# A change to a kernel

A Trainium2 kernel in Tile. Each change is traced through the code before it is run; then its result is given, and at the end why.

## The inputs

From the reference program:

~~~python
D_MODEL = 1024
BATCH = 1
SEQ = 256
DEPTH = 1
HEAD_DIM = 64
HEADS_DIFF = 4
HEADS_MOBA = 8
N_HEADS_TOTAL = HEADS_DIFF + HEADS_MOBA
DIFF_WIDTH = HEADS_DIFF * 2 * HEAD_DIM
MOBA_WIDTH = HEADS_MOBA * HEAD_DIM
MIX_WIDTH = DIFF_WIDTH + MOBA_WIDTH
IN_PROJ_WIDTH = 3 * MIX_WIDTH
DIFF_Q_BLOCK = 128
MOBA_BLOCK = 256
MOBA_TOPK = 3
MOBA_Q_CHUNK = 16
NUM_BUCKETS = 32
MAX_DISTANCE = 2048
N_GROUPS = 4
EXPERTS_PER_GROUP = 8
N_EXPERTS = N_GROUPS * EXPERTS_PER_GROUP
EXPERTS_PER_TOKEN = 2
EXPERT_HIDDEN = 256
DISPATCH_CHUNK = 256
RMS_EPS = 1e-6
NEG_INF = -1e30
DEPTH_2 = 2
N_MIXERS = 2
NORM_EPS = 1e-6
D_RNN = 128 * round(4 * D_MODEL / (3 * 128))
LRU_BLOCKS = 16
LRU_BLOCK = D_RNN // LRU_BLOCKS
LRU_C = 8.0
CONV_WIDTH = 4
FOX_HEADS = 16
FOX_HEAD_DIM = D_MODEL // FOX_HEADS
QUERY_BLOCK = 128
PEER_HEADS = 8
PEER_KEYS = 128
PEER_EXPERTS = PEER_KEYS * PEER_KEYS
PEER_TOPK = 16
PEER_QDIM = 256
PEER_HALF = PEER_QDIM // 2
TOKEN_CHUNK = 128
def setup_inputs(seed=0):
    out = dict(first_inputs(seed))
    for name, value in second_inputs(seed + 1).items():
        if name != "x":
            out[name + "_2"] = value
    return out
def setup_inputs(seed=0):
    import zlib
    import numpy as np
    out = dict(_drawn_inputs(seed))
    spreads = {}
    factors = {'lambda_q1': 8.0,
     'moba_q_g': 3.332,
     'moba_k_g': 3.183,
     'l0_mix_norm_g_2': 2.948,
     'l0_lru_conv_b_2': 3.394,
     'l0_lru_ra_b_2': 8.0,
     'l0_lru_ri_b_2': 8.0,
     'l0_ffn_norm_g_2': 4.503,
     'l0_ffn_mod_b_2': 5.556,
     'l1_mix_norm_g_2': 8.0,
     'l1_mix_mod_b_2': 8.0,
     'l1_fox_f_b_2': 2.713,
     'l1_fox_q_norm_g_2': 8.0,
     'l1_fox_k_norm_g_2': 8.0,
     'l1_ffn_norm_g_2': 4.882,
     'l1_ffn_mod_b_2': 6.735}
    for name, (base, spread) in spreads.items():
        noise = np.random.default_rng([zlib.crc32(name.encode()), seed]).standard_normal(out[name].shape)
        drawn = base * np.exp(spread * noise) if base else spread * noise
        out[name] = __import__('jax').numpy.asarray(drawn.astype(out[name].dtype))
    for name, factor in factors.items():
        out[name] = (out[name] * factor).astype(out[name].dtype)
    return out
~~~

## The kernel

This version passes the check below. Parts that the changes do not touch are left out, as marked.

~~~python
import math
from contextlib import ExitStack
import concourse.bass as bass
import concourse.tile as tile
from concourse import mybir
F32 = mybir.dt.float32
F32R = mybir.dt.float32r
BF16 = mybir.dt.bfloat16
I32 = mybir.dt.int32
U32 = mybir.dt.uint32
AF = mybir.ActivationFunctionType
ALU = mybir.AluOpType
AX = mybir.AxisListType
PSUM = bass.MemoryType.PSUM
DRAM = bass.MemoryType.DRAM
P = 128
T = 256
D = 1024
# ... lines 19 to 29 left out
class Kern:
    def __init__(self, ctx, tc, io):
        self.ctx, self.tc, self.nc, self.io = ctx, tc, tc.nc, io
        nc = self.nc
        self.cp = ctx.enter_context(tc.tile_pool(name="cp", bufs=1))
        self.sp = ctx.enter_context(tc.tile_pool(name="sp", bufs=2))
        self.pt = ctx.enter_context(tc.tile_pool(name="pt", bufs=2, space=PSUM))
        self.dp = ctx.enter_context(tc.tile_pool(name="dp", bufs=1, space=DRAM))
# ... lines 38 to 41 left out
    def consts(self):
        nc, cp = self.nc, self.cp
        tmp = ExitStack()
        jp = self.pool(tmp, "jp").tile([P, P], I32, name="jp")
# ... lines 46 to 56 left out
        tmp.close()
    def pool(self, ctx, name, bufs=1, **kw):
        return ctx.enter_context(self.tc.tile_pool(name=name, bufs=bufs, reuse_waits="tile", **kw))
# ... lines 60 to 70 left out
    def split(self, hi, lo, x):
        self.nc.scalar.activation(hi, x, AF.Copy)
        self.nc.vector.tensor_sub(lo, x, hi.bitcast(F32))
# ... lines 74 to 78 left out
    def rsqrt(self, *a):
        for _ in self.rsqrt_steps(*a):
            pass
    def rsqrt_steps(self, out, ss, scale, eps):
# ... lines 83 to 90 left out
        nc.vector.tensor_scalar(t.bitcast(I32), v.bitcast(I32), 1, None, op0=ALU.arith_shift_right)
        nc.vector.tensor_scalar(y.bitcast(I32), t.bitcast(I32), -1.0, float(0x5f3759df), op0=ALU.mult, op1=ALU.add)
# ... lines 93 to 104 left out
    def norm_T(self, scale, bias=None, parts=True, h=None, ws=None):
# ... lines 106 to 111 left out
        if ws is not None:
            ws.first(2)
# ... lines 114 to 117 left out
        nc.scalar.activation(xp[0], self.x[0].rearrange("t (p k) -> t k p", k=8), AF.Copy, scale=rs[:, 0:1])
# ... lines 119 to 121 left out
        hi = lo = None
        if parts:
            hi = self.hp.tile([P, 8, T], F32R, tag="hi", name="hi")
            lo = self.hp.tile([P, 8, T], F32R, tag="lo", name="lo")
        def part(k2):
            self.split(hi[:, 2 * k2:2 * k2 + 2], lo[:, 2 * k2:2 * k2 + 2], h[:, 2 * k2:2 * k2 + 2])
        for k2 in range(4):
# ... lines 129 to 145 left out
            if ws is not None and k2 % 2 == 0:
                ws.low()
        if parts:
            part(3)
        return h, hi, lo, xp
# ... lines 151 to 154 left out
class Stream:
    def __init__(self, K, srcs, ahead=3, raw=3, count=None):
        self.K, self.srcs, self.ahead, self.done, self.out = K, srcs, ahead, 0, {}
        self.raw, self.loaded, self.count = raw, [], count or 2 * len(srcs)
    def load(self, upto):
        while len(self.loaded) < min(upto, len(self.srcs)):
# ... lines 161 to 168 left out
    def parts(self, x):
        t = self.K.wp.tile([P, 2, 1024], F32R, tag="w", name="ws")
        return tuple(t[:x.shape[0], i, :x.shape[1] * x.shape[2]].rearrange("p (a b) -> p a b", a=x.shape[1]) for i in range(2))
    def prep(self, upto):
        while self.done < min(upto, self.count):
# ... lines 174 to 177 left out
            self.K.split(*self.out[j], x)
            self.done += 1
    def first(self, n):
        self.lows = []
        for j in range(n):
            x = self.half(j)
            self.out[j] = self.parts(x)
            self.K.nc.scalar.activation(self.out[j][0], x, AF.Copy)
            self.lows.append(x)
            self.done += 1
    def low(self):
        if self.lows:
            j = self.done - len(self.lows)
            hi, lo = self.out[j]
            self.K.nc.vector.tensor_sub(lo, self.lows.pop(0), hi.bitcast(F32))
# ... lines 193 to 195 left out
def attend(K, aw, S, units):
    nc = K.nc
    def unit(halves, t, diff, finish):
        nk = P * (t + 1)
        Pr = aw.tile([P, 2, 256], F32, tag="Pr", name="Pr", bufs=3)
        sm = aw.tile([P, 2], F32, tag="sme", name="sme", bufs=3)
# ... lines 202 to 204 left out
        def biased(r):
            Sb[r] = aw.tile([P, 256], F32, tag="Sb", name="Sb", bufs=2)
            mx[r] = aw.tile([P, 1], F32, tag="mx", name="mx", bufs=4)
            nc.vector.tensor_tensor_reduce(out=Sb[r][:, :nk], in0=S[r][:, :nk], in1=halves[r][2], scale=-1.0, scalar=-NEG,
                                           op0=ALU.add, op1=ALU.min, accum_out=mx[r])
        def exps(r):
            nc.scalar.activation(Pr[:, r, :nk], Sb[r][:, :nk], AF.Exp, bias=mx[r], scale=-1.0, accum_out=sm[:, r:r + 1])
# ... lines 212 to 222 left out
        nc.vector.reciprocal(rc, sm)
# ... lines 224 to 228 left out
        else:
            nc.scalar.activation(Pr[:, 0, :nk], Pr[:, 0, :nk], AF.Copy, scale=rc[:, 0:1])
# ... lines 231 to 238 left out
        PT = aw.tile([P, 2, 2, P], F32, tag="PT", name="PT", bufs=2)
        nc.scalar.activation(PT[:, :nr, :t + 1], tr[:, :nr, :t + 1], AF.Copy)
        yield
        yield from finish(PT)
    todo, live = list(units), []
    while todo or live:
        for new in (1, 0):
# ... lines 246 to 248 left out
            if new and todo:
                live.append(unit(*todo.pop(0)))
                next(live[-1])
            yield
def steps(g, n=1):
    for _ in range(n):
        next(g, None)
def project(K, acc, ws, y, n):
    for i in range(n):
        w = ws.get(i)
        for t in range(2):
            for h in range(2):
                K.mm3(acc[t][h], y(i, slice(t * P, (t + 1) * P)), [z[:, 0, h * 512:(h + 1) * 512] for z in w], i == 0, i == n - 1)
            yield
def finish_rows(go, done, pr, s0, s1):
    n = 0
    while done[0] < 40:
# ... lines 266 to 268 left out
        while n < to:
            steps(pr)
            n += 1
    for _ in pr:
        pass
def residual(K, acc, gate):
    nc = K.nc
    for t in range(2):
        for h in range(2):
            xs = K.x[t][:, h * 512:(h + 1) * 512]
            if gate is None:
                nc.vector.tensor_add(xs, acc[t][h], xs)
            else:
                g = K.raw(512)
                nc.vector.tensor_mul(g, acc[t][h], gate[:, h * 512:(h + 1) * 512])
                (nc.gpsimd if t else nc.vector).tensor_tensor(out=xs, in0=g, in1=xs, op=ALU.add)
def block1_attention(K):
    nc, io, sp, cp, tc = K.nc, K.io, K.sp, K.cp, K.tc
    with ExitStack() as ctx:
# ... lines 288 to 291 left out
        ws = Stream(K, [view(w_in, c * 512 + 4 * k4 * W, [[8 * W, P], [W, 4], [1, 512]]) for c, _, _ in order for k4 in range(2)])
        g1 = K.col(io["norm1_g"], "g1")
        ws.load(2)
# ... lines 295 to 312 left out
        ja = tmp[:, 384:512].bitcast(I32)
        nc.gpsimd.iota(ja, pattern=[[1, P]], base=-127, channel_multiplier=1)
        anti = tmp[:, 512:640]
        _, hi, lo, _ = K.norm_T(g1, ws=ws)
# ... lines 317 to 319 left out
        def tables():
# ... lines 321 to 352 left out
            tb0 = [K.raw(1536).rearrange("p (a b) -> p a b", a=6) for _ in range(2)]
# ... lines 354 to 357 left out
            for j in range(6):
                pf = K.pt.tile([P, 512], F32, tag="tr", name="pf")
                nc.tensor.matmul(pf, anti, tb0[j // 3][:, 2 * (j % 3):2 * (j % 3) + 2, :], start=True, stop=True)
                nc.scalar.activation(tb.rearrange("p a b -> p (a b)")[:, 512 * j:512 * j + 512], pf, AF.Copy)
# ... lines 362 to 365 left out
        def post(ps, name, gi, pool):
            if gi is None:
                nc.scalar.activation(vv[name][0], ps[0], AF.Copy)
# ... lines 369 to 383 left out
            for t in range(2):
                qn = aw.tile([P, 8, 64], F32, tag=f"qn{t}", name="qn", bufs=1)
# ... lines 386 to 389 left out
            for t in range(2):
                tr = pool.tile([P, 4, P], F32, tag="acc", name="qtr")
# ... lines 392 to 394 left out
                if t == 0:
                    nc.scalar.activation(o, tr, AF.Copy, scale=gq[:, gi:gi + 1])
# ... lines 397 to 399 left out
        def chunk(i, pool, hook):
            ps = [pool.tile([P, 512], F32, tag="acc", name="acc") for _ in range(2)]
            for j in range(4):
                w = ws.get(4 * i + j)
                for t in range(2):
                    for k in range(2):
                        kk = 2 * j + k
                        K.mm3(ps[t], (hi[:, kk, t * P:(t + 1) * P], lo[:, kk, t * P:(t + 1) * P]),
# ... lines 408 to 411 left out
        with ExitStack() as c1:
            acc = K.pool(c1, "acc1", 4, space=PSUM)
# ... lines 414 to 418 left out
            for i in range(3):
                nxt = chunk(i, acc, early)
                for g in (pend,):
                    for _ in g:
# ... lines 423 to 425 left out
        for g in (pend, tabs):
            for _ in g:
# ... lines 428 to 430 left out
        mixT = lambda c, q: (mhi[:, c, q], (mlo if c < 4 else hi)[:, c, q])
        yd = {}
        def diff_done(c, t):
            def f(PT):
# ... lines 435 to 440 left out
                nc.scalar.activation(yd[t][:, c, :], o, AF.Copy)
# ... lines 442 to 460 left out
                nc.scalar.activation(mhi[:, 0:4, q], tr, AF.Copy, scale=gsub)
                nc.vector.scalar_tensor_tensor(mlo[:, :, q], tr, gsub, mhi[:, 0:4, q].bitcast(F32), op0=ALU.mult, op1=ALU.subtract)
            return f
        def moba_done(c, t):
            def f(PT):
# ... lines 466 to 472 left out
                K.split(*mixT(4 + c, slice(t * P, (t + 1) * P)), o)
# ... lines 474 to 489 left out
        with ExitStack() as c2:
# ... lines 491 to 497 left out
            for i in range(3, 6):
                nxt = chunk(i, accB, late)
                for _ in pend:
# ... lines 501 to 503 left out
            for _ in pend:
# ... lines 505 to 507 left out
        while done[0] < 26:
            go(1)
        ps3 = K.pool(ctx, "ps3", space=PSUM)
        acc = [[ps3.tile([P, 512], F32, tag=f"op{t}{h}", name="op") for h in range(2)] for t in range(2)]
        finish_rows(go, done, project(K, acc, wo, mixT, 8), 28, 34)
        residual(K, acc, None)
CAP = 32
def block1_moe(K):
    nc, io, sp, tc = K.nc, K.io, K.sp, K.tc
    with ExitStack() as ctx:
        mp = ctx.enter_context(tc.tile_pool(name="mp", bufs=1, reuse_waits="tile"))
        mw = ctx.enter_context(tc.tile_pool(name="mw", bufs=2, reuse_waits="tile"))
        pm = ctx.enter_context(tc.tile_pool(name="pm", bufs=2, space=PSUM, reuse_waits="tile"))
# ... lines 521 to 532 left out
        _, _, _, xp = K.norm_T(g2, parts=False, h=h)
# ... lines 534 to 537 left out
        xs_ = K.hp.tile([P, 2, 8, P], F32, tag="hi", name="xs")
# ... lines 539 to 543 left out
        pl = pm.tile([P, 512], F32, tag="sm", name="pl", bufs=1)
# ... lines 545 to 547 left out
        nc.scalar.activation(LT, pl[:36, :T], AF.Copy)
# ... lines 549 to 596 left out
        pp = pm.tile([P, 2, 32], F32, tag="sm", name="pp", bufs=1)
# ... lines 598 to 606 left out
        slot = mp.tile([P, 2, 2], F32, name="slot")
        nc.vector.scalar_tensor_tensor(slot, ef, float(CAP), pos, op0=ALU.mult, op1=ALU.add)
        nc.vector.scalar_tensor_tensor(slot, over, 1e6, slot, op0=ALU.mult, op1=ALU.add)
        po = pm.tile([P, 512], F32, tag="sm", name="po", bufs=1)
# ... lines 611 to 613 left out
        nov = mp.tile([1, 1], I32, name="nov")
# ... lines 615 to 617 left out
        for g in range(4):
            nc.vector.tensor_scalar(sg[:, g], slot, -256.0 * g, None, op0=ALU.add)
        def build_oh(g):
            o = mp.tile([P, 2, 256], F32, name=f"OH{g}", tag="OH", bufs=2)
# ... lines 622 to 627 left out
        def gather_part(g, o, k):
            if k == 0:
                XG[g] = mp.tile([P, 2, 8, P], F32, name=f"XG{g}", tag="XG", bufs=3)
# ... lines 631 to 634 left out
            for kk in range(2):
                dst, src, gain = XG[g][:, :, k + kk, :], ps[:, kk, :].rearrange("p (a b) -> p a b", a=2), g2[:, k + kk:k + kk + 1]
                if k % 4:
                    nc.scalar.activation(dst, src, AF.Copy, scale=gain)
# ... lines 639 to 644 left out
        for i, src in enumerate((slot, wt)):
# ... lines 646 to 649 left out
            nc.scalar.activation(SW[:, i].rearrange("p c (a b) -> p c a b", a=2), ps, AF.Copy)
        YS, CW = {}, {}
        def expert_in(i):
            W = {}
# ... lines 654 to 670 left out
            CW[i] = mw.tile([P, T], F32, tag="cw", name="cw", bufs=4)
# ... lines 672 to 674 left out
        def expert_out(i, W, hid):
# ... lines 676 to 679 left out
            nc.scalar.activation(hT, ps, AF.Copy)
            YS[i] = XG[i // 2][:, i % 2].rearrange("p a b -> p (a b)")
            for h_ in range(2):
# ... lines 683 to 688 left out
                if h_:
                    nc.scalar.activation(YS[i][:, 512:], y, AF.Copy)
                else:
                    nc.vector.tensor_copy(YS[i][:, :512], y)
        def combine(i):
            for t in range(2):
                for h_ in range(2):
                    ps = pm.tile([P, 512], F32, tag="sm" if h_ else "cb", name="cb", bufs=1)
# ... lines 697 to 717 left out
        with tc.If(n > 0):
# ... lines 719 to 724 left out
            for e in range(32):
                W = [K.load(view(io[m], e * D * 256, [[2048, P], [256, 8], [1, 256]]), 2048) for m in ("w_gate", "w_up")]
                wd = K.load(view(io["w_down"], e * D * 256, [[2048, P], [D, 2], [1, D]]), 2048)
                for t in range(2):
# ... lines 729 to 742 left out
                    nc.scalar.activation(hT, ps, AF.Copy)
# ... lines 744 to 751 left out
    K.c = K.col(io["c_2"], "c")
    nc.scalar.activation(K.c, K.c, AF.Silu)
def mod_steps(K, ctx, name, banks, ahead=2):
    nc, io = K.nc, K.io
    w, b = io[name + "_mod_w_2"], io[name + "_mod_b_2"]
    acc = K.pool(ctx, "md_" + name).tile([P, 768], F32, name="macc")
# ... lines 758 to 760 left out
    for j in range(4):
        for o, at, n in ((0, 512 * j, 512), (512, 2 * D + 256 * j, 256)):
            nc.gpsimd.dma_start(acc[32 * j:32 * j + 32, o:o + n], view(b, at, [[0, 32], [1, n]]))
    srcs = [view(w, k * 3 * D, [[24 * D, P], [1, 2 * D]]) for k in range(8)]
    srcs += [view(w, k * 3 * D + 2 * D, [[24 * D, P], [3 * D, 2], [1, D]]) for k in range(0, 8, 2)]
    def run():
        pieces = []
        for i in range(len(srcs)):
            while len(pieces) < min(i + 1 + ahead, len(srcs)):
# ... lines 770 to 776 left out
            if i % 8 == 7 or i == len(srcs) - 1:
                o, n, to = (0, 512, 0) if i < 8 else (512, 256, 2 * D)
                nc.vector.tensor_add(acc[:, o:o + n], banks[i // 8][:, :n], acc[:, o:o + n])
                nc.gpsimd.dma_start(view(d, to, [[n, 4], [1, n]]), acc[0:P:32, o:o + n])
# ... lines 781 to 793 left out
AH, SL = 3, 9
# ... lines 795 to 797 left out
def lru(K):
    nc, io, sp, tc = K.nc, K.io, K.sp, K.tc
    with ExitStack() as ctx:
# ... lines 801 to 803 left out
        W = 2 * RN
# ... lines 805 to 811 left out
        ws = Stream(K, srcs, ahead=AH, raw=2, count=2 * len(srcs) - 1)
        ws.load(2)
# ... lines 814 to 820 left out
        _, hi, lo, _ = K.norm_T(sA, sB, ws=ws)
# ... lines 822 to 843 left out
        acc, lg, rows_in, outs, ready = [], [], [0], [0], {}
# ... lines 845 to 848 left out
        def chunk(i, pool, hooks):
            ps = [pool.tile([P, CH], F32, tag="acc", name="lacc", bufs=4) for _ in range(2)]
            for j in range(4):
                w = ws.get(first["x", i] + j)
                for k in range(2):
                    for t in range(2):
                        kk = 2 * j + k
                        K.mm3(ps[t], (hi[:, kk, t * P:(t + 1) * P], lo[:, kk, t * P:(t + 1) * P]),
# ... lines 857 to 859 left out
            nc.scalar.activation(rows[:, 0], ps[0], AF.Copy)
            nc.vector.tensor_copy(rows[:, 1], ps[1])
            return rows
        def chunk_T(i, pool, hooks):
            n = min(2, RN // P - 2 * i)
            ps = pool.tile([P, 2, T], F32, tag="acc", name="gacc", bufs=2 if acc else 4)
            for m in range(n):
                w = ws.get(first["g", i] + m)
                for k in range(8):
                    K.mm3(ps[:, m, :], [z[:, k, :] for z in w], (hi[:, k, :], lo[:, k, :]), k == 0, k == 7)
# ... lines 870 to 879 left out
        def post_x(rows, c):
# ... lines 881 to 921 left out
            a2 = lw.tile([LB, 4, T], F32, tag="a2", name="a2", bufs=1)
# ... lines 923 to 939 left out
            for _ in range(1):
                yield
            rows_in[0] += 4 * LB
        def post_g(ps, i):
            n = ps.shape[1]
            y = lw.tile([P, 2, T], F32, tag="gel", name="gel", bufs=3)[:, :n]
            nc.scalar.activation(y, ps, AF.Gelu)
            yield
            while rows_in[0] < (2 * i + n) * P:
# ... lines 949 to 951 left out
            h, l = (lw.tile([P, 2, T], F32R, tag="y" + r, name="y" + r, bufs=3)[:, :n] for r in ("hi", "lo"))
            nc.scalar.activation(h, y, AF.Copy)
# ... lines 954 to 958 left out
        def out(n=1):
            while acc and n and outs[0] in ready:
# ... lines 961 to 963 left out
                for t in range(2):
                    for q in range(2):
                        K.mm3(acc[t][q], (h[:, t * P:(t + 1) * P], l[:, t * P:(t + 1) * P]),
# ... lines 967 to 977 left out
        with ExitStack() as c1:
# ... lines 979 to 987 left out
        ws.ahead = 2
        pl = K.pool(ctx, "pl2", space=PSUM)
        acc += [[pl.tile([P, 512], F32, tag=f"op{t}{h}", name="op") for h in range(2)] for t in range(2)]
# ... lines 991 to 993 left out
        while hooks:
# ... lines 995 to 997 left out
        residual(K, acc, gate)
# ... lines 999 to 1009 left out
def fox(K):
    nc, io, sp, tc = K.nc, K.io, K.sp, K.tc
    W = 4 * D + 16
    H, E = 16, 64
    with ExitStack() as ctx:
        K.stream(ctx, 9)
        fp = K.pool(ctx, "fp")
# ... lines 1017 to 1019 left out
        ws = Stream(K, [view(w_in, c * 512 + 4 * k4 * W + (16 if c > 5 else 0), [[8 * W, P], [W, 4], [1, 512]])
                        for c in order for k4 in range(2)])
        ws.load(2)
        sA, sB = mod_cols(K, "l1_mix")
        wf = fp.tile([P, 8, 16], F32, name="wf")
        nc.gpsimd.dma_start(wf, view(w_in, 3 * D, [[8 * W, P], [W, 8], [1, 16]]))
        fb = fp.tile([16, 1], F32, name="fb")
        nc.gpsimd.dma_start(fb, view(io["l1_fox_f_b_2"], 0, [[1, 16], [1, 1]]))
        gn = fp.tile([66, 2], F32, name="gn")
# ... lines 1029 to 1031 left out
        mask = fp.tile([P, 256], F32, name="mask")
        mi = aw.tile([P, 256], I32, tag="Sb", name="mi", bufs=2)
        nc.gpsimd.iota(mi, pattern=[[1, 256]], base=-128, channel_multiplier=-1)
        _, hi, lo, _ = K.norm_T(sA, sB, ws=ws)
        cum = fp.tile([P, 2, 2, 16], F32, name="cum")
        def forget():
            wsp = aw.tile([P, 8, 64], F32, tag="sq", name="wfs").bitcast(F32R)
            whi, wlo = wsp[:, :, 0:16], wsp[:, :, 16:32]
            K.split(whi, wlo, wf)
            nc.vector.tensor_scalar(gn[0:64, 0:1], gn[0:64, 0:1], 0.125, None, op0=ALU.mult)
            nc.vector.tensor_scalar(mask, mi, 0.0, NEG, op0=ALU.is_gt, op1=ALU.mult)
            z = fp.tile([P, 2, 16], F32, name="fz")
            ps = K.pt.tile([P, 512], F32, tag="tr", name="fps")
            for k in range(8):
                K.mm3(ps[:16, :T], (whi[:, k, :], wlo[:, k, :]), (hi[:, k, :], lo[:, k, :]), k == 0, k == 7)
# ... lines 1047 to 1053 left out
            e = fp.tile([P, 4, 32], F32, name="fe")
# ... lines 1055 to 1059 left out
            lf = fp.tile([P, 2, 16], F32, name="lf")
# ... lines 1061 to 1069 left out
        qT = [fp.tile([66, H, T], F32, name=f"f{n}T") for n in "qk"]
        v = [fp.tile([P, D], F32, name=f"fv{t}") for t in range(2)]
        sig = fp.tile([P, 8, T], F32, name="fsig")
        ohi = fp.tile([P, 8, T], F32R, name="ohi")
        olo = fp.tile([P, 4, T], F32R, name="olo")
        oT = lambda c, q: (ohi[:, c, q], (olo if c < 4 else hi)[:, c, q])
        def chunk(i, pool, hook):
            ps = [pool.tile([P, 512], F32, tag="acc", name="facc") for _ in range(2)]
            for j in range(4):
                w = ws.get(4 * i + j)
                for k in range(2):
                    for t in range(2):
                        kk = 2 * j + k
                        K.mm3(ps[t], (hi[:, kk, t * P:(t + 1) * P], lo[:, kk, t * P:(t + 1) * P]),
# ... lines 1084 to 1086 left out
        def chunk_T(i, pool, hook):
            ps = [pool.tile([P, 2, T], F32, tag="acc", name="foacc") for _ in range(2)]
            wt = []
            for j in range(4):
                wt.append(ws.get(4 * i + j))
            for m in range(4):
                for k in range(8):
                    w = wt[k // 2]
                    c = slice(m * P, (m + 1) * P)
                    K.mm3(ps[m // 2][:, m % 2, :], (w[0][:, k % 2, c], w[1][:, k % 2, c]), (hi[:, k, :], lo[:, k, :]), k == 0, k == 7)
                hook(m)
            return ps
        def post_qk(ps, half, qi, pool):
# ... lines 1100 to 1112 left out
            for t in range(2):
                qn = aw.tile([P, 8, 66], F32, tag=f"qn{t}", name="fqn", bufs=1)
# ... lines 1115 to 1120 left out
            for t in range(2):
                for g in range(2):
                    tr = pool.tile([66, 4, P], F32, tag="acc", name="fqtr")
# ... lines 1124 to 1126 left out
                    if g == 0:
                        nc.scalar.activation(o, tr, AF.Copy, scale=gn[:, qi:qi + 1])
# ... lines 1129 to 1132 left out
        def post_v(ps, half):
            nc.scalar.activation(v[0][:, half * 512:half * 512 + 512], ps[0], AF.Copy)
# ... lines 1135 to 1140 left out
        def segment(half, pool, hook):
            pend = iter(())
            for i in range(4):
# ... lines 1144 to 1147 left out
                for _ in pend:
# ... lines 1149 to 1152 left out
            for _ in pend:
                pass
        def finish(c, t):
            def f(PT):
# ... lines 1157 to 1163 left out
                y = aw.tile([P, P], F32, tag="fy", name="fy", bufs=2)
# ... lines 1165 to 1167 left out
                nc.scalar.activation(yh, y, AF.Copy, scale=0.5)
# ... lines 1169 to 1177 left out
        with ExitStack() as c1:
            acc = K.pool(c1, "pf", 4, space=PSUM)
            pmd = K.pool(c1, "pmd", space=PSUM)
            md = mod_steps(K, ctx, "l1_ffn", [pmd.tile([P, 512], F32, name=f"md{i}") for i in range(2)])
            fg = forget()
            def both(j):
                steps(fg)
                steps(md)
            segment(0, acc, both)
        ps2 = K.pool(ctx, "fps2", space=PSUM)
        att = attend(K, aw, [ps2.tile([P, 256], F32, name=f"S{r}") for r in range(2)], units)
        done = [0]
        def go(n):
            steps(att, n)
            done[0] += n
        with ExitStack() as c2:
            acc = K.pool(c2, "pf2", 4, space=PSUM)
            segment(1, acc, lambda j: go(1))
        w = io["l1_fox_out_w_2"]
        wo = Stream(K, [view(w, 2 * j * P * D, [[D, P], [P * D, 2], [1, D]]) for j in range(4)], ahead=2)
        wo.load(2)
        ps3 = K.pool(ctx, "fps3", space=PSUM)
        acc = [[ps3.tile([P, 512], F32, tag=f"op{t}{h}", name="op") for h in range(2)] for t in range(2)]
        gate = gate_rows(K, "l1_mix", K.raw(D))
        finish_rows(go, done, project(K, acc, wo, oT, 8), 18, 34)
        residual(K, acc, gate)
PH, PK, TK = 8, 128, 16
# ... lines 1205 to 1217 stand in the diff
        fw = K.pool(R, "pw", 2)
        K.stream(R, 8)
        pq = K.pool(R, "pq", space=PSUM)
        def run(g):
            for _ in g:
                pass
        sA, sB = mod_cols(K, f"l{L}_ffn")
        qw = {}
        def weights(n):
            if n < PH and n not in qw:
                qw[n] = K.load(view(io[pre + "q_w_2"], n * 256, [[8 * 2048, P], [2048, 8], [1, 256]]))
        weights(0)
        sk = [K.load(view(io[pre + f"subkey{i + 1}_2"], 0, [[P, P], [P * P, 8], [1, P]])) for i in range(2)]
        weights(1)
        h = rp.tile([P, 8, T], F32, name="h")
        skT = rp.tile([P, 2, 8, P], F32, name="skT")
        ioc = rp.tile([P, NCAND], F32, name="ioc")
        nc.gpsimd.iota(ioc, pattern=[[1, NCAND]], base=0, channel_multiplier=0, allow_small_or_imprecise_dtypes=True)
        ss = rp.tile([P, 2, 3], F32, name="pss")
        rs = rp.tile([P, 2], F32, name="prs")
        junk = pq.tile([P, 512], F32, tag="sc", name="junkp")
        xpt = K.raw().rearrange("p (a b c) -> p a b c", a=2, b=8)
        for n in range(2, 5):
            weights(n)
        for t in range(2):
# ... lines 1243 to 1247 left out
        def scaled(t, k, on_act):
            xk = K.x[t].rearrange("t (p k) -> t k p", k=8)[:, k:k + 4]
            if on_act:
                nc.scalar.activation(xpt[:, t, k:k + 4], xk, AF.Copy, scale=rs[:, t:t + 1])
# ... lines 1252 to 1280 left out
        nc.scalar.activation(skT[:, 0], sks[0], AF.Copy)
        qT, S4, scored = {}, {}, set()
        def query(n, t0=0, nt=2):
# ... lines 1284 to 1293 left out
            nc.scalar.activation(qT[n][:, :, c], ps[:, :, c], AF.Copy)
        def score(n, t0=0, nt=2):
            ps = pq.tile([P, 2, 2, P], F32, tag="sc", name="psc")
            q = qT[n]
            if n not in S4:
                S4[n] = rp.tile([P, 2, 2, P], F32, tag="S4", name="S4", bufs=8)
# ... lines 1300 to 1302 left out
            nc.scalar.activation(S4[n][:, t0:t0 + nt], ps[:, t0:t0 + nt], AF.Copy)
# ... lines 1304 to 1306 left out
        S0 = [pq.tile([P, P], F32, tag=n, name="psc0") for n in ("sc", "sm")]
        for i in range(2):
            for k in (0, 4, 1, 5, 2, 6, 3, 7):
                nc.tensor.matmul(ps[:, i, :P], qw[0][:, k, i * P:i * P + P], h[:, k, :P], start=k == 0, stop=k == 7)
            nc.scalar.activation(qT[0][:, i, :P], ps[:, i, :P], AF.Copy)
            if i == 0:
                keys(1)
                nc.scalar.activation(skT[:, 1], sks[1], AF.Copy)
            nc.tensor.matmul(S0[i], qT[0][:, i, :P], skT[:, i, 0, :], start=True, stop=True)
        run(query(1, 0, 1))
        score(1, 0, 1)
        for k in (0, 4):
            scaled(1, k, True)
        for g in range(2):
            ps = turned(1, g)
            for k in range(4 * g, 4 * g + 4):
                modulated(1, ps, k, True)
        xr = []
        for t in range(2):
            x_ = px.tile([P, 8, P], F32, name=f"xr{t}", tag=f"xr{t}")
            xr.append(x_.rearrange("t k p -> t p k"))
        def token_rows(t):
            for k in range(8):
                nc.tensor.transpose(xr[t].rearrange("t p k -> t k p")[:, k, :], h[:, k, t * P:(t + 1) * P], K.ident)
        for t in range(2):
            token_rows(t)
        def scores():
            for n, t0 in ((2, 0), (0, 1), (1, 1)) + tuple((n, 0) for n in range(3, PH)):
                yield from query(n, t0, 2 - t0)
                yield
                score(n, t0, 2 - t0)
                yield
        scoring = scores()
        def need(n, t):
            while (n, t) not in scored:
# ... lines 1342 to 1350 stand in the diff
            yield
            for val, idx, x, y in jobs:
                nc.vector.match_replace(out=y, in_to_replace=val[:, 0:8], in_values=x, imm_value=-3.0e38)
            yield
            for val, idx, x, y in jobs:
                nc.vector.max_index(out=idx[:, 0:8], in_max=val[:, 0:8], in_values=x)
            yield
            for val, idx, x, y in jobs:
                nc.vector.max(out=val[:, 8:16], in_=y)
            yield
            for val, idx, x, y in jobs:
                nc.vector.max_index(out=idx[:, 8:16], in_max=val[:, 8:16], in_values=y)
            yield
        def first_key(n0, nh, t, ix, tci):
            ixf = fw.tile([P, 2, 4, TK], F32, tag="ixf", name="ixf")[:, :, :nh]
            nc.vector.tensor_scalar(ixf[:, 0], ix[:, 0], float(PK), None, op0=ALU.mult)
            nc.vector.tensor_copy(ixf[:, 1], ix[:, 1])
            key = fw.tile([P, 4, NCAND], F32, tag="key", name="key")[:, :nh]
            for a, na, o, nb in CAND:
                shp = [P, nh, na, nb]
                nc.vector.tensor_tensor(out=key[:, :, o:o + na * nb].rearrange("p h (a b) -> p h a b", a=na),
                                        in0=ixf[:, 0, :, a:a + na, None].to_broadcast(shp),
                                        in1=ixf[:, 1, :, None, 0:nb].to_broadcast(shp), op=ALU.add)
            c = fw.tile([P, 4, TK], F32, tag="cf", name="cf")[:, :nh]
            nc.vector.tensor_copy(c, tci)
            for i in range(TK):
# ... lines 1377 to 1382 left out
        st = rp.tile([P, 2, TK], BF16, name="st")
        stf = rp.tile([P, TK], F32, name="stf")
        for a, na, o, nb in CAND:
            nc.gpsimd.iota(stf[:, a:a + na], pattern=[[nb, na]], base=o, channel_multiplier=0, allow_small_or_imprecise_dtypes=True)
        io16 = rp.tile([P, TK], BF16, name="io16")
# ... lines 1388 to 1390 left out
        def keys_of(n0, nh, t, ix, tci):
            N = nh * TK
            if n0 == 1:
                nc.vector.tensor_copy(st[:, 0], stf)
                steps_of(st[:, 1], st[:, 0])
                nc.vector.tensor_copy(io16, ioc[:, :TK])
            big = lambda tag: fw.tile([P, 4 * TK, TK], BF16, tag=tag, name=tag, bufs=1)[:, :N]
            rows = lambda x: x.rearrange("p h k -> p (h k)")
            all_ = lambda x: x.to_broadcast([P, N, TK])
            picks = lambda x: x[:, :, None, :].to_broadcast([P, nh, TK, TK])
            heads = lambda x: x.rearrange("p (h i) k -> p h i k", h=nh)
            c = fw.tile([P, 4, TK], BF16, tag="cb", name="cb")[:, :nh]
            nc.vector.tensor_copy(c, tci)
            x = fw.tile([P, 2, 4, TK], BF16, tag="xb", name="xb")[:, :, :nh]
            nc.vector.tensor_copy(x, ix)
            d = fw.tile([P, 4, TK], BF16, tag="db", name="db")[:, :nh]
            steps_of(d, x[:, 0])
            r = fw.tile([P, 3, 4 * TK], F32, tag="rab", name="rab")[:, :, :N]
# ... lines 1409 to 1417 left out
            b = fw.tile([P, 4 * TK], BF16, tag="bb", name="bb")[:, :N]
# ... lines 1419 to 1426 left out
        def route(n0, nh, t):
            v = fw.tile([P, 2, 4, TK], F32, tag="tv", name="tv")[:, :, :nh]
            ix = fw.tile([P, 2, 4, TK], U32, tag="tix", name="tix")[:, :, :nh]
            for m in range(nh):
                y = fw.tile([P, 2, P], F32, tag="ty", name="ty")
                if n0 + t == 0:
                    for i in range(2):
                        yield from top16([(v[:, i, m], ix[:, i, m], S0[i], y[:, i])])
                    continue
                need(n0 + m, t)
                yield from top16([(v[:, i, m], ix[:, i, m], S4[n0 + m][:, t, i, :], y[:, i]) for i in range(2)])
            cand = fw.tile([P, 4, NCAND], F32, tag="cand", name="cand")[:, :nh]
            for a, na, o, nb in CAND:
                shp = [P, nh, na, nb]
                nc.vector.tensor_tensor(out=cand[:, :, o:o + na * nb].rearrange("p h (a b) -> p h a b", a=na),
                                        in0=v[:, 0, :, a:a + na, None].to_broadcast(shp),
                                        in1=v[:, 1, :, None, 0:nb].to_broadcast(shp), op=ALU.add)
            yield
            tci = fw.tile([P, 4, TK], U32, tag="tci", name="tci")[:, :nh]
            for m in range(0, nh, 2):
                y = fw.tile([P, 2, NCAND], F32, tag="cy", name="cy")
                yield from top16([(ts[:, t, n0 + q, :], tci[:, q], cand[:, q], y[:, q - m]) for q in range(m, min(m + 2, nh))])
            yield from (first_key if n0 + t == 0 else keys_of)(n0, nh, t, ix, tci)
        def softmax(t):
            d = act[:, t]
            g = ts[:, t]
# ... lines 1453 to 1466 stand in the diff
            nc.vector.tensor_copy(f12.rearrange("p i a b -> p i (a b)"), e12)
# ... lines 1468 to 1478 stand in the diff
        bgd = []
        def step(n=1):
            for _ in range(n):
                while bgd:
                    try:
                        next(bgd[0])
                        break
                    except StopIteration:
                        bgd.pop(0)
        def finish(g):
            while g in bgd:
                step()
        run(route(0, 1, 0))
        X = ExitStack()
        x1 = [K.pool(X, f"x1{i}", side="right").tile([P, D], F32R, name=f"x1{i}") for i in range(2)]
        f8 = lambda z: z.rearrange("t (p k) -> t p k", k=8)
        def rows():
# ... lines 1496 to 1502 stand in the diff
            slots(1, ts[:, 1])
            yield
            nc.vector.scalar_tensor_tensor(eidT, eT[1][:, 0], float(PK), eT[1][:, 1], op0=ALU.mult, op1=ALU.add)
            yield
        x0 = rp.tile([P, D], F32, name="x0")
        nc.scalar.activation(x0.rearrange("t (p k) -> t p k", k=8), xr[0], AF.Copy)
        for i in range(2):
            nc.scalar.activation(f8(x1[i][:64]), xr[1][64 * i:64 * i + 64], AF.Copy)
        r0 = {n: route(n, nh, 0) for n, nh in ((1, 1), (2, 2), (4, 4))}
        r1 = [route(0, 4, 1), route(4, 4, 1), second()]
        bgd += [r0[1], rows(), r0[2], r0[4]] + r1
        def dot(i, g):
            d = dots[:, i // TK, i % TK:i % TK + 1]
            if i > PEFROM and i % PEDOT == 0:
                gT = rp.tile([P, 8, P], F32, tag="gT", name="gT")
                ps = px.tile([P, 8, P], F32, tag="xr1", name="gtr")
                for k in range(8):
                    nc.tensor.transpose(ps[:, k, :], g[:, k:D:8], K.ident)
                nc.scalar.activation(gT, ps, AF.Copy)
                yield
                yield
                ps = pq.tile([P, P], F32, tag="sm", name="gdot")
                for k in range(8):
                    nc.tensor.matmul(ps, gT[:, k, :], h[:, k, 0:P], start=k == 0, stop=k == 7)
                yield
# ... lines 1528 to 1530 left out
            elif i % PDOT[0] == PDOT[1] and i > 8 and bgd:
                nc.gpsimd.tensor_tensor(out=g, in0=g, in1=x0, op=ALU.mult)
                nc.scalar.activation(g, g, AF.Copy, accum_out=d)
# ... lines 1534 to 1536 left out
        late, open_ = [], []
        def onward():
            for f in list(open_):
                if next(f, 1) == 1:
                    open_.remove(f)
        for i in range(PH * TK):
            n, s = divmod(i, TK)
            if s == 0 and n in r0:
                finish(r0[n])
            g = gp.tile([P, D], F32, tag="g", name="gu")
            fetch(g, io[pre + "u_2"], eid[:, 0, n, s:s + 1])
            late.append((i, g))
            onward()
            if len(late) > LATE or i == PH * TK - 1:
                open_.append(dot(*late.pop(0)))
                next(open_[-1], None)
            step((i + 1) * RATE // PH // TK - i * RATE // PH // TK)
            next(scoring, None)
        for x in late:
            open_.append(dot(*x))
            onward()
        while open_:
            onward()
        while bgd:
            step()
        nc.scalar.activation(act[:, 0], dots, AF.Gelu)
# ... lines 1563 to 1571 stand in the diff
        p3 = K.pool(O, "p3", space=PSUM)
# ... lines 1573 to 1580 stand in the diff
            o2 = ow.tile([P, 4, P], F32, tag="o2", name="o2")
            ow1 = ow.tile([P, 4, P], F32, tag="ow1", name="ow1", bufs=2)
            if dve:
                nc.vector.tensor_tensor(out=o2, in0=iof[:, None, :].to_broadcast([P, 4, P]),
                                        in1=eT[t][:, 1, j:j + 4, None].to_broadcast([P, 4, P]), op=ALU.is_equal)
            for q in range(4):
                if not dve:
                    nc.scalar.activation(o2[:, q], iof, AF.Abs, bias=ne2[t][:, j + q:j + q + 1])
                nc.scalar.activation(ow1[:, q], o1[:, :, q], AF.Copy, scale=wT[t][:, j + q:j + q + 1])
            if not dve:
                nc.scalar.activation(o2, o2, AF.Relu, bias=1.0, scale=-1.0)
            yield
            ps = K.pt.tile([P, 4, P], F32, tag="tr", name="wps")
            for q in range(4):
                nc.tensor.matmul(ps[:, q, :], o2[:, q], ow1[:, q], start=True, stop=True)
            yield
            nc.scalar.activation(Wt[:, :, t * P + j:t * P + j + 4], ps.rearrange("p q e -> p e q"), AF.Copy)
            yield
        def bcast(j):
            ps = px.tile([P, D], F32, tag=f"xr{j % 3}", name="xb") if j % 3 < 2 else p3.tile([P, D], F32, tag="xr2", name="xb")
            for q in range(0, D, 512):
                nc.tensor.matmul(ps[:, q:q + 512], K.pair[:, j % 64:j % 64 + 1].to_broadcast([P, P]), x1[j // 64][:, q:q + 512], start=True, stop=True)
            return ps
        ready = {0: [(0, j) for j in range(0, P, 4)], 1: []}
        flow, turn_ = [], [0]
        def build():
# ... lines 1607 to 1614 left out
                    next(f)
                    flow.append(f)
                    break
        def weigh(j):
            c = slice(j - 3, j + 1)
            nc.vector.tensor_mul(wT[1][:, c], wT[1][:, c], eT[1][:, 2, c])
            ready[1].append((1, j - 3))
        xb = [bcast(0), bcast(1)]
        for j in range(P):
            g = gp.tile([P, D], F32, tag="g", name="gu")
            fetch(g, io[pre + "u_2"], eidT[:, j:j + 1])
            if j + 2 < P:
                xb.append(bcast(j + 2))
            nc.vector.scalar_tensor_tensor(g, g, 1.0, xb.pop(0), op0=ALU.mult, op1=ALU.mult, accum_out=dT[:, j:j + 1])
            if j % 4 == 3:
                nc.scalar.activation(wT[1][:, j - 3:j + 1], dT[:, j - 3:j + 1], AF.Gelu)
            if j % 2 == 1:
                build()
            if j and j % 4 == 0:
                weigh(j - 1)
        weigh(P - 1)
        rows_ = {}
        def load(e):
            if e < P:
                rows_[e] = gp.tile([P, D], F32, tag="g", name="vr")
                nc.sync.dma_start(rows_[e], view(io[pre + "v_2"], e * P * D, [[D, P], [1, D]]))
# ... lines 1641 to 1662 stand in the diff
        nc.vector.tensor_scalar(eidh, eid[:, 0], float(D // DG), float(D // DG - 1), op0=ALU.mult, op1=ALU.add)
        gacc = vp.tile([P, DG], F32, tag="gacc", name="gacc", bufs=1)
        got, todo = [], list(range(P))
        def slot():
            n = todo.pop(0)
            got.append((n, vp.tile([P, DG], F32, tag="gv", name="gv", bufs=6)))
            fetch(got[-1][1], table, eidh[:, n // TK, n % TK:n % TK + 1])
        def mix():
            n, g = got.pop(0)
            w = act[:, 0].rearrange("p a b -> p (a b)")[:, n:n + 1]
            if n == 0:
                nc.vector.tensor_scalar(gacc, g, w, None, op0=ALU.mult)
            else:
                nc.vector.scalar_tensor_tensor(gacc, g, w, gacc, op0=ALU.mult, op1=ALU.add)
        acc = [px.tile([P, 2, 512], F32, tag=f"xr{t}", name="dacc") for t in range(2)]
        def dense(e):
            vh, vl, w = his.pop(e), rows_.pop(e), ws.pop(e)
            for t in range(2):
                c = slice(t * P, t * P + P)
# ... lines 1682 to 1710 stand in the diff
LATE = 5
ODVE = ((), (0, 1, 2, 3))
def body(ctx, tc, *args):
    io = {}
    for name, a in zip(_INS, args):
        io[name] = a[0] if len(a.shape) > 1 and a.shape[0] == 1 and name != "c_2" else a
    out = args[len(_INS)][0]
    K = Kern(ctx, tc, io)
    for t in range(2):
        (K.nc.sync, K.nc.scalar)[t].dma_start(K.x[t], io["x"][t * P:(t + 1) * P, :])
    with ExitStack() as c:
        K.stream(c, 13)
        block1_attention(K)
        block1_moe(K)
    lru(K)
    peer(K, 0)
    fox(K)
    peer(K, 1)
    for t in range(2):
        (K.nc.sync, K.nc.scalar)[t].dma_start(out[t * P:(t + 1) * P, :], K.x[t])
_INS = [
    'x', 'norm1_g', 'w_in', 'diff_q_g', 'diff_k_g', 'lambda_q1',
    'lambda_k1', 'lambda_q2', 'lambda_k2', 'diff_sub_g', 'moba_q_g', 'moba_k_g',
    'rel_bias', 'w_out', 'norm2_g', 'router_group', 'router_expert', 'w_gate',
    'w_up', 'w_down', 'c_2', 'l0_mix_norm_g_2', 'l0_mix_mod_w_2', 'l0_mix_mod_b_2',
    'l0_lru_in_w_2', 'l0_lru_conv_w_2', 'l0_lru_conv_b_2', 'l0_lru_ra_w_2', 'l0_lru_ra_b_2', 'l0_lru_ri_w_2',
# ... lines 1737 to 1743 left out
def kernel(**inputs):
# ... lines 1745 to 1751 left out
    for name in _INS:
        a = _np.ascontiguousarray(inputs[name])
        arrays[f"in_{name}_dram"] = a
        args.append(nc.dram_tensor(f"in_{name}_dram", a.shape, _mybir.dt.from_np(a.dtype), kind="ExternalInput").ap())
    for i, (shape, dtype) in enumerate(_OUTS):
        dt = _mybir.dt.from_np(_np.dtype(dtype))
        args.append(nc.dram_tensor(f"out_{i}_dram", shape, dt, kind="ExternalOutput").ap())
    with _tile.TileContext(nc) as tc, ExitStack() as ctx:
# ... lines 1760 to 1762 left out
~~~

## The check

Each version is built for the chip and then run in the instruction-level simulator with its race detector on. The run must end, and the outputs must be finite and agree with the reference within bounds. A version can fail by a data race, a semaphore race, a deadlock, NaN or inf, wrong values, a read of memory that it has not written, or a refusal by the build. The simulator fills memory that was never written with NaN and refuses most reads of bytes that still belong to an earlier tile. Tile gives a tile its slot at its first write; tiles of one tag take their slots in the order in which the code first writes them, while other ready work may be reordered; a deadlock over slots is found when the kernel is built. The race detector takes semaphore waits and drains, with what follows from them, as order. Queue order serves between TensorE's matmuls and transposes, except in the row-tile case below; on another engine it does not order a compute instruction's write after an earlier compute instruction's read, whatever the distance. It also counts as data races, when nothing orders them, two engines on one PSUM bank and 32-partition quadrant, reads included; two matmuls from different row tiles of one tiling mode into one bank and quadrant; and two Pool instructions in which different Q7 cores both read or both write the same 16 partitions, the cores being counted from each operand's start partition. A wait on an engine's compute instruction covers its earlier compute instructions. Most reads of SBUF or PSUM bytes last written under another tensor's name are refused, padding included.

## Change 1, to the kernel above

~~~diff
--- before.py
+++ after.py
@@ -1205,13 +1205,15 @@
 CAND = ((0, 1, 0, 16), (1, 1, 16, 8), (2, 2, 24, 5), (4, 4, 34, 3), (8, 8, 46, 1))
 NCAND = 54
 AHEAD = 5
-DG = 256
+DG = 512
 def peer(K, L):
     nc, io, sp, tc = K.nc, K.io, K.sp, K.tc
     pre = f"l{L}_peer_"
     with ExitStack() as ctx:
         gp = K.pool(ctx, "gp", 8, side="right")
         fp = K.pool(ctx, "pp")
+        F = ExitStack()
+        fq = K.pool(F, "fq", side="right")
         px = K.pool(ctx, "px", space=PSUM)
         R = ExitStack()
         rp = K.pool(R, "rp")
@@ -1342,9 +1344,9 @@
                 next(scoring)
         eid = fp.tile([P, 2, PH, TK], I32, name="eid")
         ef = rp.tile([P, TK], F32, name="ef")
-        dots = fp.tile([P, PH, TK], F32, name="dots")
+        dots = fq.tile([P, PH, TK], F32, name="dots")
         act = fp.tile([P, 2, PH, TK], F32, name="act")
-        ts = fp.tile([P, 2, PH, TK], F32, name="ts")
+        ts = fq.tile([P, 2, PH, TK], F32, name="ts")
         def top16(jobs):
             for val, idx, x, y in jobs:
                 nc.vector.max(out=val[:, 0:8], in_=x)
@@ -1453,14 +1455,14 @@
             nc.vector.tensor_tensor(out=d, in0=g, in1=g[:, :, 0:1].to_broadcast([P, PH, TK]), op=ALU.subtract)
             nc.scalar.activation(g, d, AF.Exp)
             yield
-            sm = fp.tile([P, PH], F32, name=f"psm{t}")
+            sm = fq.tile([P, PH], F32, name=f"psm{t}")
             nc.vector.reduce_sum(sm, g, axis=AX.X)
             nc.vector.reciprocal(sm, sm)
             nc.vector.tensor_tensor(out=g, in0=g, in1=sm[:, :, None].to_broadcast([P, PH, TK]), op=ALU.mult)
         eT, e1b, ne2, wT = {}, {}, {}, {}
         def slots(t, w):
-            e12 = fp.tile([P, 2, P], I32, tag="e12", name="e12")
-            f12 = fp.tile([P, 2, PH, TK], F32, tag="f12", name="f12")
+            e12 = fq.tile([P, 2, P], I32, tag="e12", name="e12")
+            f12 = fq.tile([P, 2, PH, TK], F32, tag="f12", name="f12")
             e_ = eid[:, t].rearrange("p a b -> p (a b)")
             nc.vector.tensor_scalar(e12[:, 0], e_, 7, None, op0=ALU.arith_shift_right)
             nc.vector.tensor_scalar(e12[:, 1], e_, PK - 1, None, op0=ALU.bitwise_and)
@@ -1468,11 +1470,11 @@
             ps = K.pt.tile([P, 3, P], F32, tag="tr", name="eTp")
             for i, x in enumerate((f12[:, 0], f12[:, 1], w)):
                 nc.tensor.transpose(ps[:, i, :], x.rearrange("p a b -> p (a b)"), K.ident)
-            eT[t] = fp.tile([P, 3, P], F32, name=f"eT{t}")
+            eT[t] = fq.tile([P, 3, P], F32, name=f"eT{t}")
             nc.scalar.activation(eT[t], ps, AF.Copy)
-            e1b[t] = fp.tile([P, P], BF16, name=f"e1b{t}")
+            e1b[t] = fq.tile([P, P], BF16, name=f"e1b{t}")
             nc.vector.tensor_copy(e1b[t], ps[:, 0])
-            ne2[t] = fp.tile([P, P], F32, name=f"ne2{t}")
+            ne2[t] = fq.tile([P, P], F32, name=f"ne2{t}")
             nc.vector.tensor_scalar(ne2[t], ps[:, 1], -1.0, None, op0=ALU.mult)
         def fetch(dst, table, idx):
             nc.gpsimd.indirect_dma_start(out=dst, out_offset=None, in_=table, in_offset=bass.IndirectOffsetOnAxis(ap=idx, axis=0))
@@ -1496,7 +1498,7 @@
             for i in range(2):
                 nc.vector.tensor_sub(f8(x1[i][64:]), xr[1][64 * i:64 * i + 64], f8(x1[i][:64].bitcast(F32)))
                 yield
-        eidT = fp.tile([P, P], I32, name="eidT")
+        eidT = fq.tile([P, P], I32, name="eidT")
         def second():
             yield from softmax(0)
             yield from softmax(1)
@@ -1563,9 +1565,9 @@
         nc.vector.tensor_mul(act[:, 0], act[:, 0], ts[:, 0])
         S4.clear()
         R.close()
-        iof = fp.tile([P, P], F32, name="iof")
+        iof = fq.tile([P, P], F32, name="iof")
         nc.gpsimd.iota(iof, pattern=[[1, P]], base=0, channel_multiplier=0, allow_small_or_imprecise_dtypes=True)
-        io4 = fp.tile([P, P, 4], BF16, name="io4")
+        io4 = fq.tile([P, P, 4], BF16, name="io4")
         nc.vector.tensor_copy(io4, iof[:, :, None].to_broadcast([P, P, 4]))
         wt = K.pool(ctx, "wt")
         O = ExitStack()
@@ -1573,8 +1575,8 @@
         ow = K.pool(O, "ow", 3)
         Wt = wt.tile([P, P, T], F32, name="Wt")
         slots(0, act[:, 0])
-        wT[0], wT[1] = eT[0][:, 2], fp.tile([P, P], F32, name="wT1")
-        dT = fp.tile([P, P], F32, name="dT")
+        wT[0], wT[1] = eT[0][:, 2], fq.tile([P, P], F32, name="wT1")
+        dT = fq.tile([P, P], F32, name="dT")
         def group(t, j, dve):
             o1 = ow.tile([P, P, 4], BF16, tag="o1", name="o1", bufs=2)
             nc.vector.tensor_tensor(out=o1, in0=io4, in1=e1b[t][:, None, j:j + 4].to_broadcast([P, P, 4]), op=ALU.is_equal)
@@ -1641,22 +1643,24 @@
         his, ws = {}, {}
         def vparts(e):
             if e < P and e not in his:
-                his[e] = vp.tile([P, D], F32R, tag="vh", name="vh")
+                his[e] = vp.tile([P, D], F32R, tag="vh", name="vh", bufs=3)
                 lo = gp.tile([P, D], F32R, tag="g", name="vl")
                 K.split(his[e], lo, rows_[e])
                 rows_[e] = lo
         def wparts(e):
             if e < P:
-                ws[e] = [vp.tile([P, T], F32R, tag=n, name=n) for n in ("whi", "wlo")]
-                K.split(*ws[e], Wt[:, e, :])
+                hi, lo = ws[e] = [vp.tile([P, T], F32R, tag=n, name=n) for n in ("whi", "wlo")]
+                nc.scalar.activation(hi, Wt[:, e, :], AF.Copy)
+                nc.gpsimd.tensor_sub(lo, Wt[:, e, :], hi.bitcast(F32))
         for e in range(AHEAD):
             load(e)
         while flow or ready[0] or ready[1]:
             build()
         O.close()
         X.close()
+        F.close()
         vp = K.pool(ctx, "vp", 2)
-        for e in range(2):
+        for e in range(3):
             vparts(e)
         table = io[pre + "v_2"].rearrange("r (a c) -> (r a) c", c=DG)
         eidh = fp.tile([P, PH, TK], I32, name="eidh")
@@ -1682,29 +1686,32 @@
                 for i, l, r in ((0, w[0], vh), (1, w[0], vl), (2, w[1], vh)):
                     for q in range(2):
                         n = 512 - (DG if q > t else 0)
-                        nc.tensor.matmul(acc[t][:, q, :n], l[:, c], r[:, 512 * q:512 * q + n], start=e == 0 and i == 0, stop=e == P - 1 and i == 2)
+                        if n:
+                            nc.tensor.matmul(acc[t][:, q, :n], l[:, c], r[:, 512 * q:512 * q + n], start=e == 0 and i == 0, stop=e == P - 1 and i == 2)
         def close(*jobs):
             for t, q, a, tmp, eng in jobs:
                 nc.vector.tensor_mul(tmp, a, gate[:, q])
             for t, q, a, tmp, eng in jobs:
                 eng.tensor_add(K.x[t][:, q], tmp, K.x[t][:, q])
+        def mixed(e):
+            return max(e - 1, 0) * P // (P - 2)
         wparts(0)
+        for _ in range(6):
+            slot()
         for e in range(P):
             load(e + AHEAD)
             wparts(e + 1)
             dense(e)
-            vparts(e + 2)
-            if len(got) > 4 or got and not todo:
+            vparts(e + 3)
+            for _ in range(mixed(e) - mixed(e - 1)):
                 mix()
-            while todo and (P - len(todo)) * (P - 12) < (e + 1) * P:
-                slot()
-            if e == P - 9:
+                if todo:
+                    slot()
+            if e == P - 6:
                 gate = gate_rows(K, f"l{L}_ffn", gp.tile([P, D], F32, tag="g", name="gate"))
-        while got:
-            mix()
         close((0, slice(D - DG, D), gacc, gacc, nc.vector),
               *((t, slice(512 * q, 512 * q + 512 - (DG if q > t else 0)), acc[t][:, q, :512 - (DG if q > t else 0)], gp.tile([P, D], F32, tag="g", name="gtmp")[:, :512 - (DG if q > t else 0)], (nc.gpsimd, nc.vector)[t])
-                for t in range(2) for q in range(2)))
+                for t in range(2) for q in range(2) if DG < 512 or q <= t))
 RATE = 160
 PDOT = (5, 4)
 PEDOT, PEFROM = 4, 36
~~~

### Trace

1. The diff in order.
   - `DG` goes from 256 to 512.
   - A right-side SBUF pool `fq` on its own stack `F` opens between `pp` and `px`.
   - `dots`, `ts`, `psm{t}`, `e12`, `f12`, `eT`, `e1b`, `ne2`, `eidT`, `iof`, `io4`, `wT1` and `dT` move from `fp` to `fq`.
   - Tag `vh` gets 3 buffers instead of 2.
   - `wparts` puts the low part on Pool.
   - `F.close()` precedes `vp`, and `vparts` runs three ahead.
   - `dense` skips matmuls of width 0.
   - `mixed(e)` paces `mix`/`slot`, with six slots issued up front.
   - The gate moves to e = 122, the trailing drain goes, and `close` drops the (0,1) job.

2. Lifetimes of the moved tiles: is any read after `F.close()`?
   - `dots` and `ts` are last read by the Gelu, by `tensor_mul(act[:, 0], act[:, 0], ts[:, 0])` and by `slots(1, ts[:, 1])`, all before the loops over P.
   - `eidT` is read by the fetches of the 128-trip token loop.
   - `eT`, `e1b`, `ne2`, `iof`, `io4` and `wT` are read in `group`, and `while flow or ready[0] or ready[1]: build()` empties that before the close.
   - `dT` ends with the Gelu into `wT[1]`, and `weigh(P - 1)` also comes earlier.
   - After the close, `eidh` reads `eid` and `mix` reads `act`. Both stayed in `fp`.

3. Pool nesting: on the right side the opening order is `gp`, `fq`, `x10`, `x11`. Closing is `X.close()`, `F.close()`, then `gp` with `ctx`. `R` and `O` hold left or PSUM pools. The order is last in, first out on each side. `vp` may now grow over bytes of `fq`. Its pool has `reuse_waits="tile"`, and every `fq` reader is already in the program, so a new tile waits on issued work only.

4. Space. In the `vp` phase, per partition:
   - Old `vp`: `gacc` 1024 + `gv` 6·1024 + `vh` 2·4096 + `whi`/`wlo` 4·1024 = 19456 bytes.
   - New `vp`: 2048 + 12288 + 12288 + 4096 = 30720, a growth of 11264.
   - Removed from this phase: `dots` 512, `ts` 1024, `psm` 64, `e12` 1024, `f12` 1024, `eT` 3072, `e1b` 512, `ne2` 1024, `eidT` 512, `iof` 512, `io4` 1024, `wT1` 512, `dT` 512, together 11328.
   - The new total is 64 bytes below the old one, which was built. Every size is a multiple of 32. In earlier phases `fp` plus `fq` equals the old `fp`.

5. The gather with `DG` = 512.
   - `table` becomes 32768 rows of 512.
   - `eidh` = 2·eid + 1, at most 32767, in bounds and exact in fp32. Row 2r+1 is columns 512..1023 of expert row r.
   - `gv` and `gacc` are [P, 512], matching `fetch`.
   - `gacc` therefore holds the upper half of the output for tokens 0..127.

6. The dense side.
   - For t=0, q=1, n = 512 − 512 = 0, and `if n:` skips it. For (0,0), (1,0) and (1,1), n = 512, one PSUM bank each. Start is at e=0, i=0 and stop at e=127, i=2, per bank.
   - Is the unwritten bank `acc[0][:, 1]` read? `if DG < 512 or q <= t` leaves only (0,0), (1,0) and (1,1), so it is not.
   - The first job adds `gacc` into `K.x[0][:, 512:1024]`; the others cover the remaining three quarters. Columns are covered once each. The Pool add on `K.x[0][:, 0:512]` is disjoint from the Vector add on the upper half.

7. Pacing: can `got` be empty at a `mix`, or keep a leftover?
   - `mixed(e)` = max(e−1,0)·128//126. e=0: 0−0. e=1: 0. e=2: 1. e=64: 63·128//126 = 64 against 62·128//126 = 62, two mixes. e=127: 126·128//126 = 128.
   - The differences sum to 128. Slots are 6 at first plus one after each of the first 122 mixes, giving 128. `got` holds 6 until `todo` is empty, then falls to 0 at e=127.
   - The removed `while got` would find nothing. `n == 0` initialises `gacc` at the first mix.
   - Each `slot` follows a `mix` that was the last reader of one `gv` buffer, so six buffers serve.

8. Tags `vh` and `g`.
   - `vparts(0..2)` fills three `vh`; `dense(e)` is the last reader of `his[e]`, then `vparts(e + 3)` takes that slot. At e=0 it needs rows_[3], loaded among 0..4; at e=124 it makes 127, and 128 is stopped by `e < P`.
   - `g` order: L0..L4, lo0..lo2, then L(e+5), lo(e+3) per trip. Counting in turn with 8 slots, L(e+5) has index 2e+8 and follows L(e+1), already split. For e ≥ 2, lo(e+3), index 2e+9, follows lo(e−1), already read by `dense(e−1)`. The first trips: lo3 follows L1 and lo4 follows L3, both split.
   - The gate at e=122 comes after L127 (252) and lo125 (253), so it has index 254 and follows L124, split. lo126 follows lo122, lo127 follows L125. The three `gtmp` follow lo123, L126 and lo124, all finished. No wait points at a later instruction.

9. Pool's new subtraction: `nc.gpsimd.tensor_sub(lo, Wt[:, e, :], hi.bitcast(F32))`. All three operands are SBUF, which the Trainium skill's GPSIMD page permits; that engine is barred only from PSUM. All start at partition 0, so each Q7 core stays with its own 16 partitions. `hi` is written by ScalarE under its own name just before, and `lo` is written as F32R, the dtype that the matmul takes. The skill does not say anything about an F32R output on Pool.

10. Does Pool close a wait cycle? Its queue holds gathers that wait for `mix` on VectorE and low parts that wait for `dense(e-1)` to free `wlo`. At e=0, `wparts(1)` takes the second buffer without waiting. At e=1, `wparts(2)` waits on `dense(0)`, whose inputs are `wparts(0)` and `vparts(0)`, both earlier. Each wait points backwards in program order. Tile makes the waits from the accesses: `lo` to the matmul, and the matmul to the next `lo`.

11. Gate: it is traced at e=122 and first read in `close`, after the loop. Its DRAM source is made by `mod_steps`, whose printed write precedes `peer`. The body of `gate_rows` is left out; only its time of call changes.

12. Weighing: no slot wait points forward, the mix counts are exact, and the unused PSUM bank is not read. The riskiest new accesses are the Pool write of `wlo` and the reuse of `fq` bytes by `vp`. The first is closed by all-SBUF operands at partition 0 with tracked dependencies, the second by the `build()` drain before `F.close()`. The space margin rests on a sum 64 bytes below a version that builds. The forecast is a pass, with a small doubt over the F32R output on Pool and the tight space.

Verdict before the run: it passes the check (chance of passing: 83 in 100).

### Result

The version passed the check.

## Why change 1 passed

A near version deadlocked:

~~~text
DeadlockException: Deadlock detected!
Tile vh_12000 (needed by I-12002, InstActivation from kernel.py::72) is waiting for a slot of tag 'vh' (without tag= or offset=, a tile's tag is its name) of pool 'vp' (bufs=3); all of that tag's slots are held by vh_11924, vh_11948, vh_11976.
Tile gv_11957 (needed by I-11960, InstDMACopy from kernel.py::1480) is waiting for a slot of tag 'gv' (without tag= or offset=, a tile's tag is its name) of pool 'vp' (bufs=6); all of that tag's slots are held by gv_11833, gv_11857, gv_11881, gv_11905, gv_11929, gv_11953.
If the tiles on a line above must be live at the same time, raise bufs= for their tag or give some of them another tag.
[cut]
~~~

From that version to this one:

~~~diff
--- before.py
+++ after.py
@@ -1694,5 +1694,9 @@
             for t, q, a, tmp, eng in jobs:
                 eng.tensor_add(K.x[t][:, q], tmp, K.x[t][:, q])
+        def mixed(e):
+            return max(e - 1, 0) * P // (P - 2)
         wparts(0)
+        for _ in range(6):
+            slot()
         for e in range(P):
             load(e + AHEAD)
@@ -1700,12 +1704,10 @@
             dense(e)
             vparts(e + 3)
-            if len(got) > 4 or got and not todo:
+            for _ in range(mixed(e) - mixed(e - 1)):
                 mix()
-            while todo and (P - len(todo)) * (P - 12) < (e + 1) * P:
-                slot()
+                if todo:
+                    slot()
             if e == P - 6:
                 gate = gate_rows(K, f"l{L}_ffn", gp.tile([P, D], F32, tag="g", name="gate"))
-        while got:
-            mix()
         close((0, slice(D - DG, D), gacc, gacc, nc.vector),
               *((t, slice(512 * q, 512 * q + 512 - (DG if q > t else 0)), acc[t][:, q, :512 - (DG if q > t else 0)], gp.tile([P, D], F32, tag="g", name="gtmp")[:, :512 - (DG if q > t else 0)], (nc.gpsimd, nc.vector)[t])
~~~

The weak point is the gather's place among six `gv` buffers. Here six `slot()` calls fill them, and every later `slot()` stands directly after a `mix()`, so the tile it needs has its last reader already issued and `got` never exceeds 6. `mixed(e)` rises by 0, 1 or 2 and ends at 128, so all rows are consumed.

In the near version each trip mixed at most once, while `(P - len(todo)) * (P - 12) < (e + 1) * P` issued 128/116 gathers per trip. The gathers issued after trip e number ceil(128(e+1)/116). Mixing starts at e=4. Trip 9 issues two and leaves 6 live. Trip 19 goes from 21 to 23 issued: the mix leaves 5, two slots make 7. The seventh gather needs a release from a `mix()` written in the next trip, which can still run; trip 29 goes from 32 to 34 issued, the mix leaves 6, two slots make 8, and the last gather needs a release from a `mix()` written two trips later.

The message agrees: six `gv` tiles 24 ids apart up to gv_11953, then gv_11957 only 4 later, waiting. The blocked vh_12000 likely closes the loop: its slot needs a `dense`, whose `wlo` is written on Pool behind the waiting gather. The remaining edge back to the mix is cut from the message. The rule, slots granted in first-write order with a cycle found at build, comes from the checker's description and this message.

The trace in hindsight. The forecast was right. Step 7 decided it, with "Each `slot` follows a `mix` that was the last reader of one `gv` buffer"; step 10 supplied the Pool side of a possible cycle.

By its own count in turn, step 8 is false at "For e ≥ 2, lo(e+3), index 2e+9, follows lo(e−1)". In that count, at e=2, index 13 follows index 5, which is lo0, not lo1; the claim holds from e=3. In the same count its "follows L(e+1)" also fails early: L5 follows L0, L7 follows L4, L8 follows lo1. All those predecessors are finished, so its finding stands.

The space sums in step 4 recount correctly. The result settles the doubts over the 64-byte margin and the F32R output on Pool for this check; the chip is not run. Step 11 rested on the left-out `gate_rows`.

To carry over. When gathers into a fixed set of buffers are paced against their consumers, count the live tiles through the trips where the rate formula issues two, and check that each reuse is written after the consumer that frees it, especially where other needed work shares the gather's queue.
